# A change to a kernel

A Trainium2 kernel in raw Bass. Each change is traced through the code before it is run; then its result is given, and at the end why.

## The inputs

From the reference program:

~~~python
D_MODEL = 1024
BATCH = 1
SEQ = 1024
DEPTH = 1
DEC_BATCH = 1
DEC_SEQ = 64
PAST_LEN = 2048
CHUNK = 64
RET_HEADS = 4
RET_DK = 128
RET_DV = 128
RET_WIDTH = RET_HEADS * RET_DV
SB_HEADS = 8
SB_HEAD_DIM = 64
SB_WIDTH = SB_HEADS * SB_HEAD_DIM
MIX_WIDTH = RET_WIDTH + SB_WIDTH
IN_WIDTH = 2 * RET_HEADS * RET_DK + 2 * RET_WIDTH + 3 * SB_WIDTH
SB_BLOCK = 128
ROPE_BASE = 10000.0
N_GROUPS = 4
EXPERTS_PER_GROUP = 4
N_EXPERTS = N_GROUPS * EXPERTS_PER_GROUP
TOP_K_IN_GROUP = 2
D_EXPERT = 512
DEEPNORM_ALPHA = (2.0 * DEPTH) ** 0.25
DEEPNORM_BETA = (8.0 * DEPTH) ** -0.25
LN_EPS = 1e-5
kernel_name = 'hymba_retention_stickbreaking_hmoe_stream_step'
~~~

The reference program's inputs, by name, type and shape:

~~~text
x_prompt: float32 [1, 1024, 1024]
x_sample: float32 [1, 64, 1024]
cache_sb_k: float32 [1, 1, 8, 2048, 64]
cache_sb_v: float32 [1, 1, 8, 2048, 64]
state_ret: float32 [1, 1, 4, 128, 128]
c_prompt: float32 [1, 1024]
c_sample: float32 [1, 1024]
w_in: float32 [1, 1024, 3584]
w_out: float32 [1, 1024, 1024]
ret_norm_g: float32 [1, 512]
sb_norm_g: float32 [1, 512]
w_ada_mix: float32 [1, 1024, 3072]
b_ada_mix: float32 [1, 3072]
ln_mix_g: float32 [1, 1024]
ln_mix_b: float32 [1, 1024]
w_ada_ffn: float32 [1, 1024, 3072]
b_ada_ffn: float32 [1, 3072]
ln_ffn_g: float32 [1, 1024]
ln_ffn_b: float32 [1, 1024]
w_group: float32 [1, 1024, 4]
b_group: float32 [1, 4]
w_router: float32 [1, 1024, 16]
b_router: float32 [1, 16]
w_e_gate: float32 [1, 16, 1024, 512]
w_e_up: float32 [1, 16, 1024, 512]
w_e_down: float32 [1, 16, 512, 1024]
~~~

## The kernel

This version passes the check below. Parts that the changes do not touch are left out, as marked.

~~~python
from contextlib import ExitStack
import numpy as np
import concourse.bass as bass
from concourse import mybir
ALU = mybir.AluOpType
ACT = mybir.ActivationFunctionType
AX = mybir.AxisListType
F32 = mybir.dt.float32
BF16 = mybir.dt.bfloat16
I32 = mybir.dt.int32
P = 128
D = 1024
KC = D // P
SEQ = 1024
DEC = 64
PAST = 2048
TILES = SEQ // P + 1
LAST = TILES - 1
TOK = SEQ + DEC
RET_HEADS = 4
SB_HEADS = 8
PAIRS = SB_HEADS // 2
HD = 64
GROUPS = 4
EPG = 4
EXPERTS = 16
F = 512
FC = F // P
ALPHA = 2.0 ** 0.25
EPS = 1e-5
NEG = -1.0e30
CHUNK_SCALE = HD ** -0.5
MAX_BLOCKS = 33
LOG_GAMMA = np.log1p(-np.exp2(-5.0 - np.arange(RET_HEADS)))
STEPS_BEFORE = [0, 9, 18, 27, 39, 48, 57, 66]
C_IDENT = 0
C_CAUSAL = 128
C_NEG = C_CAUSAL + 128
C_NEGS = C_NEG + 128
C_GQ = C_NEGS + 64
C_GK = C_GQ + 4
C_TRI = C_GK + 4
C_FIRST = C_TRI + 128
C_VALID = C_FIRST + 4
C_LIMIT = C_VALID + TILES
C_MAIN = C_LIMIT + 8
C_COS = C_MAIN
C_SIN = C_COS + TILES * 64
C_END = C_SIN + TILES * 128
# ... lines 50 to 73 left out
    def __init__(self, eng, sem):
        self.eng, self.sem, self.n = eng, sem, 0
    def __call__(self, ins):
        ins.then_inc(self.sem, 1)
        self.n += 1
        self.eng.wait_ge(self.sem, self.n)
def rows_of(t):
    return P if t < LAST else DEC
# ... lines 82 to 94 left out
def stream_step(nc, a):
    (x_prompt, x_sample, cache_k, cache_v, state_ret, c_prompt, c_sample, w_in, w_out, ret_norm_g, sb_norm_g,
     w_ada_mix, b_ada_mix, ln_mix_g, ln_mix_b, w_ada_ffn, b_ada_ffn, ln_ffn_g, ln_ffn_b, w_group, b_group,
     w_router, b_router, w_e_gate, w_e_up, w_e_down, consts, y_prompt, y_sample, k_prompt, v_prompt,
     state_prompt, k_sample, v_sample, state_sample, mod_rows, x1_dram, h2_dram, y_dram) = a
    with ExitStack() as ctx:
        arena = ctx.enter_context(nc.sbuf_tensor("arena", [P, 53100], F32))
        psum = [ctx.enter_context(nc.psum_tensor(f"psum{i}", [P, 2, 512], F32)) for i in range(4)]
        def bank(i):
            return psum[i // 2][:, i % 2, :]
        def sem(name):
            return ctx.enter_context(nc.semaphore(name))
        top = [0]
        def region(n):
            off = top[0]
            top[0] += n
            return off
        def view(off, *dims, dt=F32):
            n = int(np.prod(dims))
            v = arena[:, off:off + n]
            if dt is not F32:
                v = v.bitcast(dt)
            names = "abcd"[:len(dims)]
            if len(dims) == 1:
                return v
            return v.rearrange(f"p ({' '.join(names)}) -> p {' '.join(names)}",
                               **{k: d for k, d in zip(names, dims)})
        r_const = region(C_MAIN)
        r_small = region(1550)
        r_tmp = region(2560)
        r_a = region(8704)
        r_w = region(8192)
        r_m = region(9216)
        r_sq = region(4352)
        r_b = region(17920)
        assert top[0] <= 53100, top[0]
        cst = view(r_const, C_MAIN)
        rot = view(r_sq, C_END - C_MAIN)
        ident = cst[:, C_IDENT:C_IDENT + 128]
        small = [r_small]
        def tiny(*dims, dt=F32):
            off = small[0]
            small[0] += int(np.prod(dims))
            assert small[0] <= r_small + 1550
            return view(off, *dims, dt=dt)
        half_ident = tiny(64).bitcast(BF16)
        half_neg = tiny(64).bitcast(BF16)
# ... lines 142 to 192 left out
        U = view(r_tmp, 2, 4, 128)
# ... lines 194 to 197 left out
        gate_sig = view(r_tmp, 2, 512)
# ... lines 199 to 233 left out
        s_op, s_ope, s_ve1, s_nm1, s_ve2, s_nm2 = [sem(n) for n in
            ("out_projected", "out_read", "ln_variance", "ln_shift", "ln0_variance", "ln0_shift")]
        s_xh, s_x1, s_h2a, s_h2 = sem("ln_applied"), sem("x1_ready"), sem("h_scaled"), sem("h2_ready")
# ... lines 237 to 241 left out
            ("counts_ready", "one_hots_ready", "lists_summed", "lists_ready")]
        s_e = [[sem(f"expert_{w}_in{i}") for w in ("gate", "up", "down")] for i in range(2)]
        s_edone = sem("expert_done")
        s_idx, s_hg, s_htr, s_hT = sem("index_ready"), sem("rows_gathered"), sem("rows_turned2"), sem("block_hT")
        s_gu, s_sg, s_g1, s_aT, s_yp, s_ye, s_ys = [sem(n) for n in
            ("gate_up_ready", "gate_sig", "gate_silu", "act_ready", "down_ready", "y_copied", "y_stored")]
        s_frow = sem("final_rows_in")
        s_y0 = [sem(f"y_gathered{t}") for t in range(TILES)]
        s_x1i = sem("x1_in")
        s_cve, s_crs, s_cnm, s_cxh, s_cg, s_cy = [sem(n) for n in
            ("fin_variance", "fin_first", "fin_shift", "fin_applied", "fin_gained", "fin_ready")]
        s_cacc, s_yo = sem("fin_sum"), sem("y_out")
        s_go = sem("queue_order")
        s_fill = sem("unused_rows_cleared")
        units = attention_units()
        NU = len(units)
# ... lines 258 to 263 left out
        N_OUT = n
# ... lines 265 to 276 left out
        NS = len(steps)
# ... lines 278 to 309 left out
        N_TURN = turn_no
        assert N_TURN == 27
        def ada_src(j):
            w = w_ada_mix if j < 6 else w_ada_ffn
            return w[0, :, (j % 6) * 512:(j % 6 + 1) * 512].rearrange("(k p) n -> p k n", p=P)
        def ret_pos(i):
            return i // 4, i % 4
        def gamma_chunk(t, h):
            return float(np.exp(LOG_GAMMA[h] * rows_of(t)))
# ... lines 319 to 338 left out
        def width(u):
            _, a_, i, tl, _, _ = units[u]
            return sum(64 if (i == LAST and t == 16) else 128 for t in tl)
        def scan_buf(u):
            if units[u][4]:
                return pf[:, first_no[u] % 3, :]
            return pc[:, cont_no[u] % 2, :]
# ... lines 346 to 348 left out
        x1 = view(r_b + 8192 + 4096, 2, D)
        h2 = view(r_b + 8192 + 6144, 2, D)
        h2T = view(r_b + 8192 + 8192, KC, P)
        ew = [[view(r_m, KC, F), view(r_m + 4096, KC, F), view(r_sq, FC, D)],
              [view(r_a, KC, F), view(r_a + 4096, KC, F), view(r_w, FC, D)]]
        rows8 = view(r_b, 4, D)
        hg = view(r_b + 4096, D)
        hTb = view(r_b + 5120, KC, P)
        aT = view(r_b + 6144, FC, P)
        sgb = view(r_b + 6656, 2, P)
        g1b = view(r_b + 6912, 2, P)
        yb = view(r_b + 7168, D)
        ya = [view(r_m + D * t, D) for t in range(TILES)]
        yc = [view(r_a + D * t if t < LAST else r_sq, D) for t in range(TILES)]
        x1c = [view(r_b + 8192 + D * t if t < 6 else r_w + 4096 + D * (t - 6), D) for t in range(TILES)]
        zero_rows = view(r_b + 16384, D)
        rt = [r_tmp]
        def rtiny(*dims, dt=F32):
            off = rt[0]
            rt[0] += int(np.prod(dims))
            assert rt[0] <= r_tmp + 2560
            return view(off, *dims, dt=dt)
# ... lines 371 to 400 left out
        slot_i = rtiny(2, 9, dt=I32)
        gi = rtiny(MAX_BLOCKS, dt=I32)
        tok_f = rtiny(9)
        place_oh = view(r_b, 18, P)
        past = view(r_b + 2304, 18, MAX_BLOCKS + 1)
        block_oh = view(r_b + 3072, 18, MAX_BLOCKS)
        block_tok = view(r_b + 3840, 18, MAX_BLOCKS)
        starts = view(r_b + 4608, MAX_BLOCKS + 1)
        places = view(r_b + 4672, P)
        starts_i = view(r_b + 4864, MAX_BLOCKS + 1, dt=I32)
        places_i = view(r_b + 4928, P, dt=I32)
        slot_block = view(r_b + 5120, 18)
        slot_place = view(r_b + 5184, 18)
        idc = rtiny(1, dt=I32)
        def weights_turned(act, u):
            _, _, i, tl, _, _ = units[u]
            b = bank(3 + u % 2).rearrange("p (t q) -> p t q", q=P)
            act.wait_ge(s_wt, u + 1)
            if u >= 3:
                act.wait_ge(s_pv, u - 2)
            n_full = len(tl) - (i == LAST and tl[-1] == 16)
            last = nc.scalar.activation(wT[:, u % 3, 0:n_full], b[:, 0:n_full], ACT.Copy)
            if n_full < len(tl):
                last = nc.scalar.activation(wT[0:64, u % 3, n_full], b[0:64, n_full], ACT.Copy)
            last.then_inc(s_wte, 1)
        def norm_scalars(step, G, r, col):
            c = slice(col, col + 1)
            step(G.tensor_tensor(ln_rstd[0:r, c], ln_ve[0:r, c], mhalf[0:r, 0:1], ALU.pow))
            step(G.tensor_tensor(ln_nmr[0:r, c], ln_mv[0:r, col, 0:1], ln_rstd[0:r, c], ALU.mult))
            return G.tensor_scalar(ln_nmr[0:r, c], ln_nmr[0:r, c], -1.0, None, ALU.mult)
        block = ctx.enter_context(nc.Block())
        @block.sync
        def _(sp):
# ... lines 434 to 444 left out
            def load_win(g):
                if g >= 2:
                    sp.wait_ge(s_proj, STEPS_BEFORE[g - 1])
                sp.dma_start(win[g % 2], w_in[0, :, col_of[g]:col_of[g] + 512].rearrange("(k p) n -> p k n", p=P)
                             ).then_inc(s_win[g % 2], 16)
            def load_ada(j):
                if j < 6:
                    sp.wait_ge(s_lt, 24)
                    sp.wait_ge(s_adat, 4)
                else:
                    sp.wait_ge(s_acc, 2 * (j - 5))
                sp.dma_start(ada_m[j % 2], ada_src(j)).then_inc(s_adaM[j % 2], 16)
                if j >= 6:
                    sp.wait_ge(s_rowo, 2 * (j - 5))
                b = (b_ada_mix if j < 6 else b_ada_ffn)[0:1, (j % 6) * 512:(j % 6 + 1) * 512]
                sp.dma_start(bias_row[0:1, j % 2], b).then_inc(s_bias[j % 2], 16)
# ... lines 461 to 496 left out
            def load_cache(pair):
                if pair:
                    sp.wait_ge(s_kt, 4 * pair)
                for hh in range(2):
                    sp.dma_start(kc[:, :, hh, :], cache_k[0, 0, 2 * pair + hh].rearrange("(t p) d -> p t d", p=P)
                                 ).then_inc(s_kc[0], 16)
                if pair:
                    sp.wait_ge(s_pv, per_pair * pair)
                for hh in range(2):
                    sp.dma_start(vc[:, :, hh, :], cache_v[0, 0, 2 * pair + hh].rearrange("(t p) d -> p t d", p=P)
                                 ).then_inc(s_kc[1], 16)
# ... lines 508 to 515 left out
            def mod_row(ada, s, part):
                return mod_rows[ada, s:s + 1, part * D:(part + 1) * D].to_broadcast([P, D])
# ... lines 518 to 523 left out
            def load_x(t):
                r = rows_of(t)
                if t >= 2:
                    sp.wait_ge(s_ve1, t - 1)
                src = x_prompt[0, t * P:t * P + r, :] if t < LAST else x_sample[0]
                sp.dma_start(xin[0:r, t % 2, :], src).then_inc(s_x5[t % 2], 16)
            def store_5(t):
                r = rows_of(t)
                sp.wait_ge(s_x1, t + 1)
                sp.dma_start(x1_dram[t * P:t * P + r, :], x1[0:r, t % 2, :]).then_inc(s_x1o[t % 2], 16)
                sp.wait_ge(s_h2, t + 1)
                sp.dma_start(h2_dram[t * P:t * P + r, :], h2[0:r, t % 2, :]).then_inc(s_h2o[t % 2], 16)
            load_x(0)
            load_x(1)
            def load_expert(e, k):
                for i, w in enumerate((w_e_gate, w_e_up, w_e_down)):
                    sp.dma_start(ew[k][i], w[0, e].rearrange("(k p) n -> p k n", p=P)).then_inc(s_e[k][i], 16)
            sp.wait_ge(s_mt, 24)
            load_expert(0, 0)
            for t in range(TILES):
                if t + 2 < TILES:
                    load_x(t + 2)
                store_5(t)
            sp.wait_ge(s_op, TILES)
            load_expert(1, 1)
            sp.wait_ge(s_lg, 9)
# ... lines 550 to 552 left out
            sp.wait_ge(s_h2o[1], 16 * 4)
            sp.wait_ge(s_h2, 9)
            sp.wait_ge(s_hg, 16)
            for slot, src in enumerate((mod_row(1, 0, 2), mod_row(1, 1, 2),
                                        ln_ffn_g[0].unsqueeze(0).to_broadcast([P, D]),
                                        ln_ffn_b[0].unsqueeze(0).to_broadcast([P, D]))):
                sp.dma_start(rows8[:, slot, :], src).then_inc(s_frow, 16)
            for t in range(TILES):
                r = rows_of(t)
                sp.dma_start(x1c[t][0:r], x1_dram[t * P:t * P + r, :]).then_inc(s_x1i, 16)
            sp.wait_ge(s_route, 1)
            total = sp.value_load(table[0:1, 16:17], min_val=1, max_val=MAX_BLOCKS - 1)
            with sp.Fori(total, MAX_BLOCKS) as b:
                sp.dma_start(y_dram[bass.ds(b * P, P), :], zero_rows).then_inc(s_fill, 16)
            with sp.Fori(1, EXPERTS // 2) as ee:
                for k in range(2):
                    sp.wait_ge(s_edone, 2 * ee + k - 1)
                    for i, w in enumerate((w_e_gate, w_e_up, w_e_down)):
                        src = w[0, bass.ds(2 * ee + k, 1)].rearrange("e (k p) n -> p (e k) n", p=P)
                        sp.dma_start(ew[k][i], src).then_inc(s_e[k][i], 16)
            for t in range(TILES):
                r = rows_of(t)
                sp.wait_ge(s_cy, t + 1)
                dst = y_prompt[0, t * P:t * P + r, :] if t < LAST else y_sample[0]
                sp.dma_start(dst, ya[t][0:r]).then_inc(s_yo, 16)
            sp.wait_ge(s_yo, 16 * TILES)
            sp.wait_ge(s_ko[0], 16 * 5)
# ... lines 580 to 582 left out
        def _(pe):
            pe_last = [None]
            def mm(*x, **y):
                pe_last[0] = nc.tensor.matmul(*x, **y)
                return pe_last[0]
# ... lines 588 to 701 left out
            def cache_turn(n):
                pair, q = n // 4, n % 4
                pe.wait_ge(s_kc[0], 32 * (pair + 1))
                if n:
                    pe.wait_ge(s_kte, n)
                for j in range(4):
                    last = nc.tensor.transpose(bank(7)[:, j * P:(j + 1) * P],
                                               kc[:, 4 * q + j].rearrange("p h d -> p (h d)"), ident)
                last.then_inc(s_kt, 1)
# ... lines 711 to 736 left out
            def wturn(u):
                _, _, i, tl, _, _ = units[u]
                pe.wait_ge(s_wm, u + 1)
                if u >= 2:
                    pe.wait_ge(s_wte, u - 1)
                for j, t in enumerate(tl):
                    r = 64 if (i == LAST and t == 16) else P
                    last = nc.tensor.transpose(bank(3 + u % 2)[0:r, j * P:(j + 1) * P],
                                               wgt[:, u % 3, j * P:j * P + r], ident)
                last.then_inc(s_wt, 1)
# ... lines 747 to 798 left out
            def h2_turned(t):
                r = rows_of(t)
                pe.wait_ge(s_h2, t + 1)
                if t:
                    pe.wait_ge(s_hte, t)
                for k in range(KC):
                    last = nc.tensor.transpose(psum[2][:, k // 4, (k % 4) * P:(k % 4) * P + r],
                                               h2[0:r, t % 2, k * P:(k + 1) * P], ident[0:r, 0:r])
                last.then_inc(s_ht, 1)
            def logits(t):
                r = rows_of(t)
                pe.wait_ge(s_hte, t + 1)
                if t == 0:
                    pe.wait_ge(s_router, 64)
                for k in range(KC):
                    last = mm(bank(6)[0:r, t * 20:t * 20 + 20], h2T[:, k, 0:r], router_w[:, k, :],
                              start=(k == 0), stop=(k == KC - 1))
                last.then_inc(s_lg, 1)
# ... lines 817 to 844 left out
            def block_turn(b):
                pe.wait_ge(s_hg, 16 * (b + 1))
                for k in range(KC):
                    last = nc.tensor.transpose(psum[1][:, k // 4, (k % 4) * P:(k % 4 + 1) * P],
                                               hg[:, k * P:(k + 1) * P], ident)
                last.then_inc(s_htr, 1)
            pe.wait_ge(s_route, 1)
            block_turn(0)
            with pe.Fori(0, EXPERTS // 2) as ee:
                for k in range(2):
                    first = pe.value_load(table[0:1, bass.ds(2 * ee + k, 1)], min_val=0, max_val=MAX_BLOCKS - 1)
                    end = pe.value_load(table[0:1, bass.ds(2 * ee + k + 1, 1)], min_val=1, max_val=MAX_BLOCKS - 1)
                    for i in range(3):
                        pe.wait_ge(s_e[k][i], 16 * ee + 16)
                    pe.sem_inc(s_go, 1)
                    with pe.Fori(first, end) as b:
                        pe.wait_ge(s_hT, b + 1)
                        for f in range(FC):
                            pe.wait_ge(s_aT, 4 * b + f + 1)
                            for w in range(2):
                                for c in range(KC):
                                    last = mm(bank(f % 2)[:, w * P:(w + 1) * P], ew[k][w][:, c, f * P:(f + 1) * P],
                                              hTb[:, c, :], start=(c == 0), stop=(c == KC - 1))
                            last.then_inc(s_gu, 1)
                        pe.wait_ge(s_hg, 16 * b + 32)
                        for c in range(KC):
                            last = nc.tensor.transpose(psum[1][:, c // 4, (c % 4) * P:(c % 4 + 1) * P],
                                                       hg[:, c * P:(c + 1) * P], ident)
                        last.then_inc(s_htr, 1)
                        pe.wait_ge(s_ye, b + 1)
                        for f in range(FC):
                            pe.wait_ge(s_aT, 4 * b + f + 3)
                            for hh in range(2):
                                last = mm(psum[2][:, hh, :], aT[:, f, :], ew[k][2][:, f, hh * 512:(hh + 1) * 512],
                                          start=(f == 0), stop=(f == FC - 1))
                        last.then_inc(s_yp, 1)
                    nc.tensor.transpose(bank(7)[0:64, 0:64], ident[0:64, 0:64], ident[0:64, 0:64]).then_inc(s_edone, 1)
        @block.scalar
        def _(act):
            A = nc.scalar.activation
            act.wait_ge(s_colv, 1)
            A(csig, colv[:, 0:16], ACT.Sigmoid).then_inc(s_csig, 1)
            for j in range(4):
                act.wait_ge(s_adap, j + 1)
                A(ada_rows[0:2, j * 512:(j + 1) * 512], bank(6 + j % 2)[0:2, :], ACT.Copy).then_inc(s_adae, 1)
            act.wait_ge(s_mod, 1)
            n = 0
# ... lines 892 to 899 left out
            def turned(n, g, t):
                r = rows_of(t)
                dst = (qhT, khT, None, None, None, skT)[g]
                act.wait_ge(s_tr, n + 1)
                b = bank(3 if n % 2 == 0 else 7)
                A(dst[:, :, t * P:t * P + r], b.rearrange("p (h c) -> p h c", h=4)[:, :, 0:r], ACT.Copy).then_inc(s_tre, 1)
# ... lines 906 to 965 left out
            def squares(v):
                pair, a_, i, _, _, _ = units[v]
                o = outs_before[v]
                act.wait_ge(s_ov, ov_after[o])
                r = rows_of(i)
                for hh in ((a_,) if i < LAST else (0, 1)):
                    h = 2 * pair + hh
                    if s_sq_n[0]:
                        act.wait_ge(s_sq, s_sq_n[0])
                    s_sq_n[0] += 1
                    A(sq_junk[0:r], mixed[0:r, i, 512 + h * 64:512 + h * 64 + 64], ACT.Square,
                      accum_out=sb_sq[0:r, i, h:h + 1]).then_inc(s_sq, 1)
# ... lines 978 to 1027 left out
            A(gsub, gsub, ACT.Exp).then_inc(s_rt2, 1)
            act.wait_ge(s_rt1, 2)
            A(dd, dd, ACT.Exp).then_inc(s_rt2, 1)
            act.wait_ge(s_route, 1)
            act.wait_ge(s_h2o[0], 80)
            act.wait_ge(s_h2o[1], 64)
            act.wait_ge(s_htr, 1)
            A(hTb.rearrange("p (a c) q -> p a (c q)", a=2), psum[1][:], ACT.Copy).then_inc(s_hT, 1)
            act.sem_inc(s_ye, 1)
            act.sem_inc(s_ys, 16)
            with act.Fori(0, EXPERTS // 2) as ee:
                for k in range(2):
                    first = act.value_load(table[0:1, bass.ds(2 * ee + k, 1)], min_val=0, max_val=MAX_BLOCKS - 1)
                    end = act.value_load(table[0:1, bass.ds(2 * ee + k + 1, 1)], min_val=1, max_val=MAX_BLOCKS - 1)
                    with act.Fori(first, end) as b:
                        for f in range(FC):
                            act.wait_ge(s_gu, 4 * b + f + 1)
                            act.wait_ge(s_g1, 4 * b + f + 1)
                            A(sgb[:, f % 2], bank(f % 2)[:, 0:P], ACT.Sigmoid).then_inc(s_sg, 1)
                        act.wait_ge(s_htr, b + 2)
                        A(hTb.rearrange("p (a c) q -> p a (c q)", a=2), psum[1][:], ACT.Copy).then_inc(s_hT, 1)
                        act.wait_ge(s_yp, b + 1)
                        act.wait_ge(s_ys, 16 * b + 16)
                        A(yb.rearrange("p (a c) -> p a c", a=2), psum[2][:], ACT.Copy).then_inc(s_ye, 1)
                        act.wait_ge(s_ye, b + 2)
                        act.dma_start(y_dram[bass.ds(b * P, P), :], yb).then_inc(s_ys, 16)
            for t in range(TILES + 2):
                if t < TILES:
                    r = rows_of(t)
                    act.wait_ge(s_y0[t], 32)
                    A(ya[t][0:r], ya[t][0:r], ACT.Copy, scale=w0[0:r, t:t + 1]).then_inc(s_crs, 1)
                v = t - 2
                if v >= 0:
# ... lines 1061 to 1065 left out
        def _(dve):
            V = nc.vector
            step = Steps(dve, s_dv)
            TT, TS, STT = V.tensor_tensor, V.tensor_scalar, V.scalar_tensor_tensor
            def done(ins, s, value):
                ins.then_inc(s, 1)
                dve.wait_ge(s, value)
# ... lines 1073 to 1083 left out
            def variance(src, r, dst):
                for hh in range(2):
                    step(V.bn_stats(stats[0:r, hh, :], src[:, hh * 512:(hh + 1) * 512]))
                step(V.bn_aggr(dst, stats[0:r].rearrange("p a b -> p (a b)")))
            def batch_ln(b, t0, t1_):
                dve.wait_ge(s_xb[b], 16)
                for t in range(t0, t1_):
                    variance(xt[0:rows_of(t), t, :], rows_of(t), mv[0:rows_of(t), t, :])
                r = rows_of(t0)
                done(TS(ve[0:r, t0:t1_], mv[0:r, t0:t1_, 1], EPS, None, ALU.add), s_ve, b + 1)
                dve.wait_ge(s_rstd, b + 1)
                step(STT(nmr[0:r, t0:t1_], mv[0:r, t0:t1_, 0], -1.0, rstd[0:r, t0:t1_], ALU.mult, ALU.mult))
                for t in range(t0, t1_):
                    x = xt[0:r, t, :]
                    done(TS(x, x, rstd[0:r, t:t + 1], nmr[0:r, t:t + 1], ALU.mult, ALU.add), s_xn, t + 1)
# ... lines 1099 to 1262 left out
            def variance_out(x, r, col, s, value):
                variance(x, r, ln_mv[0:r, col, :])
                done(TS(ln_ve[0:r, col:col + 1], ln_mv[0:r, col, 1:2], EPS, None, ALU.add), s, value)
# ... lines 1266 to 1293 left out
            def wide(v, n_=4):
                return v.unsqueeze(2).to_broadcast([P, 9, n_])
            def first_max(src, mx, dst):
                step(V.tensor_reduce(mx, src, AX.X, ALU.max))
                step(TT(eq, src, wide(mx), ALU.is_equal))
                step(TT(eq, eq, firsts, ALU.mult))
                step(V.tensor_reduce(eqm, eq, AX.X, ALU.max))
                step(TT(dst, eq, wide(eqm), ALU.is_equal))
# ... lines 1302 to 1359 left out
            done(V.tensor_copy(slot_i, sk_f), s_route, 1)
            dve.wait_ge(s_ids, 1)
            done(V.tensor_copy(gi, bank(2)[:, 0:MAX_BLOCKS]), s_gi, 1)
            dve.sem_inc(s_aT, 2)
            dve.sem_inc(s_g1, 2)
            with dve.Fori(0, EXPERTS // 2) as ee:
                for k in range(2):
                    first = dve.value_load(table[0:1, bass.ds(2 * ee + k, 1)], min_val=0, max_val=MAX_BLOCKS - 1)
                    end = dve.value_load(table[0:1, bass.ds(2 * ee + k + 1, 1)], min_val=1, max_val=MAX_BLOCKS - 1)
                    with dve.Fori(first, end) as b:
                        for f in range(FC):
                            dve.wait_ge(s_sg, 4 * b + f + 1)
                            TT(g1b[:, f % 2], sgb[:, f % 2], bank(f % 2)[:, 0:P], ALU.mult).then_inc(s_g1, 1)
                            dve.wait_ge(s_g1, 4 * b + f + 3)
                            TT(aT[:, f], g1b[:, f % 2], bank(f % 2)[:, P:2 * P], ALU.mult).then_inc(s_aT, 1)
                            dve.wait_ge(s_aT, 4 * b + f + 3)
            dve.wait_ge(s_frow, 64)
            dve.wait_ge(s_x1i, 16 * TILES)
            for t in range(TILES + 2):
                if t < TILES:
# ... lines 1380 to 1392 left out
        def _(pool):
            G = nc.gpsimd
# ... lines 1395 to 1427 left out
            for t in range(TILES + 1):
# ... lines 1429 to 1432 left out
                if v >= 0:
# ... lines 1434 to 1439 left out
                    step(G.tensor_tensor(h, h, rows5[0:r, 2 + s], ALU.mult))
                    G.tensor_tensor(h, h, rows5[0:r, 4 + s], ALU.add).then_inc(s_h2, 1)
            pool.wait_ge(s_h2, TILES)
            G.iota(starts_i, [[P, MAX_BLOCKS + 1]], base=0, channel_multiplier=0).then_inc(s_po, 1)
            G.iota(places_i, [[1, P]], base=0, channel_multiplier=0).then_inc(s_po, 1)
            step.n += 2
            pool.wait_ge(s_po, step.n)
            G.tensor_copy(starts, starts_i).then_inc(s_iota, 1)
            G.tensor_copy(places, places_i).then_inc(s_iota, 1)
            G.tensor_copy(tok_f, tok_i).then_inc(s_iota, 1)
            pool.wait_ge(s_route, 1)
# ... lines 1451 to 1457 left out
            with pool.Fori(1, total + 1) as b:
# ... lines 1459 to 1464 left out
                pool.indirect_dma_start(hg, None, h2_dram, bass.IndirectOffsetOnAxis(ap=idc[:, 0:1], axis=0)).then_inc(s_hg, 16)
            pool.wait_ge(s_fill, 16 * MAX_BLOCKS)
            pool.wait_ge(s_ys, 16 * total + 16)
            pool.sem_inc(s_go, 1)
            pool.wait_ge(s_edone, EXPERTS)
            pool.sem_inc(s_go, 1)
            def gather(t):
                r = rows_of(t)
                for kk, dst in enumerate((ya[t], yc[t])):
                    pool.indirect_dma_start(dst[0:r], None, y_dram,
                                            bass.IndirectOffsetOnAxis(ap=slot_i[0:r, kk, t:t + 1], axis=0)).then_inc(s_y0[t], 16)
            for t in range(3):
                gather(t)
            pool.wait_ge(s_frow, 64)
# ... lines 1479 to 1489 left out
def launch_shapes():
    return [("y_prompt", (1, SEQ, D)), ("y_sample", (1, DEC, D)), ("k_prompt", (1, 1, SB_HEADS, SEQ, HD)),
            ("v_prompt", (1, 1, SB_HEADS, SEQ, HD)), ("state_prompt", (1, 1, RET_HEADS, 128, 128)),
            ("k_sample", (1, 1, SB_HEADS, DEC, HD)), ("v_sample", (1, 1, SB_HEADS, DEC, HD)),
            ("state_sample", (1, 1, RET_HEADS, 128, 128))]
_INS = ['x_prompt', 'x_sample', 'cache_sb_k', 'cache_sb_v', 'state_ret', 'c_prompt', 'c_sample', 'w_in', 'w_out',
        'ret_norm_g', 'sb_norm_g', 'w_ada_mix', 'b_ada_mix', 'ln_mix_g', 'ln_mix_b', 'w_ada_ffn', 'b_ada_ffn',
        'ln_ffn_g', 'ln_ffn_b', 'w_group', 'b_group', 'w_router', 'b_router', 'w_e_gate', 'w_e_up', 'w_e_down']
def kernel(**inputs):
# ... lines 1499 to 1502 left out
    for name in _INS:
        arr = np.ascontiguousarray(inputs[name])
        arrays[f"in_{name}"] = arr
        args.append(nc.dram_tensor(f"in_{name}", arr.shape, mybir.dt.from_np(arr.dtype), kind="ExternalInput").ap())
    arrays["in_consts"] = shape_constants()
    args.append(nc.dram_tensor("in_consts", (P, C_END), F32, kind="ExternalInput").ap())
    for name, shape in launch_shapes():
        args.append(nc.dram_tensor(f"out_{name}", shape, F32, kind="ExternalOutput").ap())
    for name, shape, dt in (("mod_rows", (2, 2, 3 * D), F32), ("x1_rows", (TOK, D), F32), ("h2_rows", (TOK, D), F32),
                            ("expert_rows", (MAX_BLOCKS * P, D), F32)):
        args.append(nc.dram_tensor(name, shape, dt, kind="Internal").ap())
# ... lines 1514 to 1517 left out
~~~

## The check

Each version is built for the chip and then run in the instruction-level simulator with its race detector on. The run must end, and the outputs must be finite and agree with the reference within bounds. A version can fail by a data race, a semaphore race, a deadlock, NaN or inf, wrong values, a read of memory that it has not written, or a refusal by the build. The simulator fills memory that was never written with NaN and refuses most reads of bytes that still belong to an earlier tile.

## Change 1, to the kernel above

~~~diff
--- before.py
+++ after.py
@@ -6,6 +6,7 @@
 ACT = mybir.ActivationFunctionType
 AX = mybir.AxisListType
 F32 = mybir.dt.float32
+F32R = mybir.dt.float32r
 BF16 = mybir.dt.bfloat16
 I32 = mybir.dt.int32
 P = 128
@@ -31,6 +32,8 @@
 NEG = -1.0e30
 CHUNK_SCALE = HD ** -0.5
 MAX_BLOCKS = 33
+ARENA = 53104
+EXPERT_W = 2 * KC * F + FC * D
 LOG_GAMMA = np.log1p(-np.exp2(-5.0 - np.arange(RET_HEADS)))
 STEPS_BEFORE = [0, 9, 18, 27, 39, 48, 57, 66]
 C_IDENT = 0
@@ -98,7 +101,8 @@
      w_router, b_router, w_e_gate, w_e_up, w_e_down, consts, y_prompt, y_sample, k_prompt, v_prompt,
      state_prompt, k_sample, v_sample, state_sample, mod_rows, x1_dram, h2_dram, y_dram) = a
     with ExitStack() as ctx:
-        arena = ctx.enter_context(nc.sbuf_tensor("arena", [P, 53100], F32))
+        with nc.sbuf_tensor("arena", [P, ARENA], F32) as arena:
+            pass
         psum = [ctx.enter_context(nc.psum_tensor(f"psum{i}", [P, 2, 512], F32)) for i in range(4)]
         def bank(i):
             return psum[i // 2][:, i % 2, :]
@@ -119,15 +123,30 @@
                 return v
             return v.rearrange(f"p ({' '.join(names)}) -> p {' '.join(names)}",
                                **{k: d for k, d in zip(names, dims)})
-        r_const = region(C_MAIN)
-        r_small = region(1550)
+        r_const = region(608)
+        r_small = region(1552)
         r_tmp = region(2560)
         r_a = region(8704)
         r_w = region(8192)
         r_m = region(9216)
         r_sq = region(4352)
         r_b = region(17920)
-        assert top[0] <= 53100, top[0]
+        assert top[0] <= ARENA and C_MAIN <= 608, top[0]
+        split_places = [("low_odd", r_a, EXPERT_W), ("low_even", r_m, EXPERT_W), ("high", r_b, EXPERT_W),
+                        ("h_high", r_b + 12288, KC * P), ("h_low", r_b + 13312, KC * P),
+                        ("a_high", r_b + 14336, FC * P), ("a_low", r_b + 14848, FC * P)]
+        def named(places, dt):
+            named_ctx = ExitStack()
+            tensors, at = {}, 0
+            for name, off, n in places:
+                if off > at:
+                    named_ctx.enter_context(nc.sbuf_tensor(f"before_{name}", [P, off - at], F32))
+                tensors[name] = named_ctx.enter_context(nc.sbuf_tensor(name, [P, n], dt))
+                at = off + n
+            named_ctx.close()
+            return tensors
+        raw = named([("raw_odd", r_a, EXPERT_W), ("raw_even", r_m, EXPERT_W)], F32)
+        split = named(split_places, F32R)
         cst = view(r_const, C_MAIN)
         rot = view(r_sq, C_END - C_MAIN)
         ident = cst[:, C_IDENT:C_IDENT + 128]
@@ -135,7 +154,7 @@
         def tiny(*dims, dt=F32):
             off = small[0]
             small[0] += int(np.prod(dims))
-            assert small[0] <= r_small + 1550
+            assert small[0] <= r_small + 1552
             return view(off, *dims, dt=dt)
         half_ident = tiny(64).bitcast(BF16)
         half_neg = tiny(64).bitcast(BF16)
@@ -242,11 +261,13 @@
             ("counts_ready", "one_hots_ready", "lists_summed", "lists_ready")]
         s_e = [[sem(f"expert_{w}_in{i}") for w in ("gate", "up", "down")] for i in range(2)]
         s_edone = sem("expert_done")
-        s_idx, s_hg, s_htr, s_hT = sem("index_ready"), sem("rows_gathered"), sem("rows_turned2"), sem("block_hT")
-        s_gu, s_sg, s_g1, s_aT, s_yp, s_ye, s_ys = [sem(n) for n in
-            ("gate_up_ready", "gate_sig", "gate_silu", "act_ready", "down_ready", "y_copied", "y_stored")]
+        s_idx, s_hg, s_htr, s_hL = sem("index_ready"), sem("rows_gathered"), sem("rows_turned2"), sem("block_h_low")
+        s_hH, s_wH, s_wL = sem("block_h_high"), sem("weights_high"), sem("weights_low")
+        s_gu, s_sg, s_g1, s_a, s_at, s_aH, s_aL, s_yp, s_ye, s_ys = [sem(n) for n in
+            ("gate_up_ready", "gate_sig", "gate_silu", "act_ready", "act_turned", "act_high", "act_low",
+             "down_ready", "y_copied", "y_stored")]
         s_frow = sem("final_rows_in")
-        s_y0 = [sem(f"y_gathered{t}") for t in range(TILES)]
+        s_y0 = [sem(f"y_gathered{i}") for i in range(4)]
         s_x1i = sem("x1_in")
         s_cve, s_crs, s_cnm, s_cxh, s_cg, s_cy = [sem(n) for n in
             ("fin_variance", "fin_first", "fin_shift", "fin_applied", "fin_gained", "fin_ready")]
@@ -349,19 +370,30 @@
         x1 = view(r_b + 8192 + 4096, 2, D)
         h2 = view(r_b + 8192 + 6144, 2, D)
         h2T = view(r_b + 8192 + 8192, KC, P)
-        ew = [[view(r_m, KC, F), view(r_m + 4096, KC, F), view(r_sq, FC, D)],
-              [view(r_a, KC, F), view(r_a + 4096, KC, F), view(r_w, FC, D)]]
-        rows8 = view(r_b, 4, D)
-        hg = view(r_b + 4096, D)
-        hTb = view(r_b + 5120, KC, P)
-        aT = view(r_b + 6144, FC, P)
-        sgb = view(r_b + 6656, 2, P)
-        g1b = view(r_b + 6912, 2, P)
-        yb = view(r_b + 7168, D)
-        ya = [view(r_m + D * t, D) for t in range(TILES)]
-        yc = [view(r_a + D * t if t < LAST else r_sq, D) for t in range(TILES)]
-        x1c = [view(r_b + 8192 + D * t if t < 6 else r_w + 4096 + D * (t - 6), D) for t in range(TILES)]
-        zero_rows = view(r_b + 16384, D)
+        def weights(t, off=0):
+            return [t[:, off:off + 4096].rearrange("p (k n) -> p k n", k=KC),
+                    t[:, off + 4096:off + 8192].rearrange("p (k n) -> p k n", k=KC),
+                    t[:, off + 8192:off + 12288].rearrange("p (k n) -> p k n", k=FC)]
+        def chunk(w3, c):
+            if c < 4:
+                return w3[c % 2][:, :, c // 2 * 256:c // 2 * 256 + 256]
+            return w3[2][:, 2 * (c - 4):2 * (c - 4) + 2, :]
+        raw_w = [weights(raw[n]) for n in ("raw_even", "raw_odd")]
+        high_w = weights(split["high"])
+        low_w = [weights(split[n]) for n in ("low_even", "low_odd")]
+        rows8 = view(r_w + 3584, 4, D)
+        sg = view(r_w + 3584 + 4096, 2, 256)
+        h_high, h_low = [split[n][:].rearrange("p (k q) -> p k q", k=KC) for n in ("h_high", "h_low")]
+        a_high, a_low = [split[n][:].rearrange("p (k q) -> p k q", k=FC) for n in ("a_high", "a_low")]
+        h_high_f = split["h_high"][:].bitcast(F32).rearrange("p (a c) -> p a c", a=2)
+        a_high_f = split["a_high"][:].bitcast(F32).rearrange("p (k q) -> p k q", k=FC)
+        hg = view(r_b + 15360, D)
+        yb = view(r_b + 16384, D)
+        an = view(r_b + 17408, 2, 256)
+        zero_rows = view(r_m + EXPERT_W, D)
+        ya = [view(r_b + D * t, D) for t in range(TILES)]
+        yc = [view(r_a + D * t, D) for t in range(TILES)]
+        x1c = [view(r_m + D * t, D) for t in range(TILES)]
         rt = [r_tmp]
         def rtiny(*dims, dt=F32):
             off = rt[0]
@@ -401,16 +433,16 @@
         slot_i = rtiny(2, 9, dt=I32)
         gi = rtiny(MAX_BLOCKS, dt=I32)
         tok_f = rtiny(9)
-        place_oh = view(r_b, 18, P)
-        past = view(r_b + 2304, 18, MAX_BLOCKS + 1)
-        block_oh = view(r_b + 3072, 18, MAX_BLOCKS)
-        block_tok = view(r_b + 3840, 18, MAX_BLOCKS)
-        starts = view(r_b + 4608, MAX_BLOCKS + 1)
-        places = view(r_b + 4672, P)
-        starts_i = view(r_b + 4864, MAX_BLOCKS + 1, dt=I32)
-        places_i = view(r_b + 4928, P, dt=I32)
-        slot_block = view(r_b + 5120, 18)
-        slot_place = view(r_b + 5184, 18)
+        place_oh = view(r_w + 3584, 18, P)
+        past = view(r_w + 5888, 18, MAX_BLOCKS + 1)
+        block_oh = view(r_w + 6504, 18, MAX_BLOCKS)
+        block_tok = view(r_w + 7104, 18, MAX_BLOCKS)
+        starts = view(r_w + 7704, MAX_BLOCKS + 1)
+        places = view(r_w + 7740, P)
+        starts_i = view(r_w + 7868, MAX_BLOCKS + 1, dt=I32)
+        places_i = view(r_w + 7904, P, dt=I32)
+        slot_block = view(r_w + 8032, 18)
+        slot_place = view(r_w + 8052, 18)
         idc = rtiny(1, dt=I32)
         def weights_turned(act, u):
             _, _, i, tl, _, _ = units[u]
@@ -537,7 +569,7 @@
             load_x(1)
             def load_expert(e, k):
                 for i, w in enumerate((w_e_gate, w_e_up, w_e_down)):
-                    sp.dma_start(ew[k][i], w[0, e].rearrange("(k p) n -> p k n", p=P)).then_inc(s_e[k][i], 16)
+                    sp.dma_start(raw_w[k][i], w[0, e].rearrange("(k p) n -> p k n", p=P)).then_inc(s_e[k][i], 16)
             sp.wait_ge(s_mt, 24)
             load_expert(0, 0)
             for t in range(TILES):
@@ -557,9 +589,6 @@
                                         ln_ffn_g[0].unsqueeze(0).to_broadcast([P, D]),
                                         ln_ffn_b[0].unsqueeze(0).to_broadcast([P, D]))):
                 sp.dma_start(rows8[:, slot, :], src).then_inc(s_frow, 16)
-            for t in range(TILES):
-                r = rows_of(t)
-                sp.dma_start(x1c[t][0:r], x1_dram[t * P:t * P + r, :]).then_inc(s_x1i, 16)
             sp.wait_ge(s_route, 1)
             total = sp.value_load(table[0:1, 16:17], min_val=1, max_val=MAX_BLOCKS - 1)
             with sp.Fori(total, MAX_BLOCKS) as b:
@@ -569,7 +598,11 @@
                     sp.wait_ge(s_edone, 2 * ee + k - 1)
                     for i, w in enumerate((w_e_gate, w_e_up, w_e_down)):
                         src = w[0, bass.ds(2 * ee + k, 1)].rearrange("e (k p) n -> p (e k) n", p=P)
-                        sp.dma_start(ew[k][i], src).then_inc(s_e[k][i], 16)
+                        sp.dma_start(raw_w[k][i], src).then_inc(s_e[k][i], 16)
+            sp.wait_ge(s_edone, EXPERTS - 1)
+            for t in range(TILES):
+                r = rows_of(t)
+                sp.dma_start(x1c[t][0:r], x1_dram[t * P:t * P + r, :]).then_inc(s_x1i, 16)
             for t in range(TILES):
                 r = rows_of(t)
                 sp.wait_ge(s_cy, t + 1)
@@ -850,33 +883,46 @@
                 last.then_inc(s_htr, 1)
             pe.wait_ge(s_route, 1)
             block_turn(0)
+            def split_products(out, x_high, x_low, w_high, w_low, start, stop):
+                mm(out, x_high, w_high, start=start, stop=False)
+                mm(out, x_high, w_low, start=False, stop=False)
+                return mm(out, x_low, w_high, start=False, stop=stop)
             with pe.Fori(0, EXPERTS // 2) as ee:
                 for k in range(2):
                     first = pe.value_load(table[0:1, bass.ds(2 * ee + k, 1)], min_val=0, max_val=MAX_BLOCKS - 1)
                     end = pe.value_load(table[0:1, bass.ds(2 * ee + k + 1, 1)], min_val=1, max_val=MAX_BLOCKS - 1)
-                    for i in range(3):
-                        pe.wait_ge(s_e[k][i], 16 * ee + 16)
-                    pe.sem_inc(s_go, 1)
                     with pe.Fori(first, end) as b:
-                        pe.wait_ge(s_hT, b + 1)
+                        pe.wait_ge(s_hL, b + 1)
+                        for half in range(2):
+                            pe.wait_ge(s_wL, 12 * ee + 6 * k + 2 * half + 2)
+                            for w in range(2):
+                                cols = slice(half * 256, half * 256 + 256)
+                                for c in range(KC):
+                                    last = split_products(bank(half)[:, w * 256:w * 256 + 256], h_high[:, c, :],
+                                                          h_low[:, c, :], high_w[w][:, c, cols], low_w[k][w][:, c, cols],
+                                                          c == 0, c == KC - 1)
+                            last.then_inc(s_gu, 1)
+                        for half in range(2):
+                            pe.wait_ge(s_a, 2 * b + half + 1)
+                            for f in range(2):
+                                last = nc.tensor.transpose(bank(6)[:, (2 * half + f) * P:(2 * half + f + 1) * P],
+                                                           an[:, half, f * P:(f + 1) * P], ident)
+                            last.then_inc(s_at, 1)
+                            if half == 0:
+                                pe.wait_ge(s_hg, 16 * b + 32)
+                                for c in range(KC):
+                                    last = nc.tensor.transpose(psum[1][:, c // 4, (c % 4) * P:(c % 4 + 1) * P],
+                                                               hg[:, c * P:(c + 1) * P], ident)
+                                last.then_inc(s_htr, 1)
+                        pe.wait_ge(s_ye, b + 1)
+                        pe.wait_ge(s_wL, 12 * ee + 6 * k + 6)
                         for f in range(FC):
-                            pe.wait_ge(s_aT, 4 * b + f + 1)
-                            for w in range(2):
-                                for c in range(KC):
-                                    last = mm(bank(f % 2)[:, w * P:(w + 1) * P], ew[k][w][:, c, f * P:(f + 1) * P],
-                                              hTb[:, c, :], start=(c == 0), stop=(c == KC - 1))
-                            last.then_inc(s_gu, 1)
-                        pe.wait_ge(s_hg, 16 * b + 32)
-                        for c in range(KC):
-                            last = nc.tensor.transpose(psum[1][:, c // 4, (c % 4) * P:(c % 4 + 1) * P],
-                                                       hg[:, c * P:(c + 1) * P], ident)
-                        last.then_inc(s_htr, 1)
-                        pe.wait_ge(s_ye, b + 1)
-                        for f in range(FC):
-                            pe.wait_ge(s_aT, 4 * b + f + 3)
+                            if f % 2 == 0:
+                                pe.wait_ge(s_aL, 2 * b + f // 2 + 1)
                             for hh in range(2):
-                                last = mm(psum[2][:, hh, :], aT[:, f, :], ew[k][2][:, f, hh * 512:(hh + 1) * 512],
-                                          start=(f == 0), stop=(f == FC - 1))
+                                cols = slice(hh * 512, hh * 512 + 512)
+                                last = split_products(psum[2][:, hh, :], a_high[:, f, :], a_low[:, f, :],
+                                                      high_w[2][:, f, cols], low_w[k][2][:, f, cols], f == 0, f == FC - 1)
                         last.then_inc(s_yp, 1)
                     nc.tensor.transpose(bank(7)[0:64, 0:64], ident[0:64, 0:64], ident[0:64, 0:64]).then_inc(s_edone, 1)
         @block.scalar
@@ -1028,33 +1074,57 @@
             A(gsub, gsub, ACT.Exp).then_inc(s_rt2, 1)
             act.wait_ge(s_rt1, 2)
             A(dd, dd, ACT.Exp).then_inc(s_rt2, 1)
+            def high_parts(k, cs, loads=None):
+                for c in cs:
+                    if loads is not None and c in (0, 1, 4):
+                        act.wait_ge(s_e[k][min(c, 2)], loads)
+                    A(chunk(high_w, c), chunk(raw_w[k], c), ACT.Copy).then_inc(s_wH, 1)
+            act.wait_ge(s_h2, TILES)
+            high_parts(0, range(6), 16)
             act.wait_ge(s_route, 1)
             act.wait_ge(s_h2o[0], 80)
             act.wait_ge(s_h2o[1], 64)
             act.wait_ge(s_htr, 1)
-            A(hTb.rearrange("p (a c) q -> p a (c q)", a=2), psum[1][:], ACT.Copy).then_inc(s_hT, 1)
+            A(h_high.rearrange("p (a c) q -> p a (c q)", a=2), psum[1][:], ACT.Copy).then_inc(s_hH, 1)
             act.sem_inc(s_ye, 1)
             act.sem_inc(s_ys, 16)
-            with act.Fori(0, EXPERTS // 2) as ee:
+            def act_pair(ee, final):
                 for k in range(2):
+                    nxt, loads = 1 - k, 16 * ee + 16 + 16 * k
+                    follows = not (final and k == 1)
                     first = act.value_load(table[0:1, bass.ds(2 * ee + k, 1)], min_val=0, max_val=MAX_BLOCKS - 1)
                     end = act.value_load(table[0:1, bass.ds(2 * ee + k + 1, 1)], min_val=1, max_val=MAX_BLOCKS - 1)
                     with act.Fori(first, end) as b:
-                        for f in range(FC):
-                            act.wait_ge(s_gu, 4 * b + f + 1)
-                            act.wait_ge(s_g1, 4 * b + f + 1)
-                            A(sgb[:, f % 2], bank(f % 2)[:, 0:P], ACT.Sigmoid).then_inc(s_sg, 1)
+                        act.wait_ge(s_gu, 2 * b + 1)
+                        A(sg[:, 0], bank(0)[:, 0:256], ACT.Sigmoid).then_inc(s_sg, 1)
+                        if follows:
+                            with act.If(b + 1 == end):
+                                high_parts(nxt, (0, 1), loads)
+                        act.wait_ge(s_gu, 2 * b + 2)
+                        A(sg[:, 1], bank(1)[:, 0:256], ACT.Sigmoid).then_inc(s_sg, 1)
+                        for half in range(2):
+                            act.wait_ge(s_at, 2 * b + half + 1)
+                            A(a_high[:, 2 * half:2 * half + 2], bank(6)[:, half * 256:half * 256 + 256].rearrange(
+                                "p (f q) -> p f q", f=2), ACT.Copy).then_inc(s_aH, 1)
                         act.wait_ge(s_htr, b + 2)
-                        A(hTb.rearrange("p (a c) q -> p a (c q)", a=2), psum[1][:], ACT.Copy).then_inc(s_hT, 1)
+                        A(h_high.rearrange("p (a c) q -> p a (c q)", a=2), psum[1][:], ACT.Copy).then_inc(s_hH, 1)
+                        if follows:
+                            with act.If(b + 1 == end):
+                                high_parts(nxt, (2, 3))
                         act.wait_ge(s_yp, b + 1)
                         act.wait_ge(s_ys, 16 * b + 16)
                         A(yb.rearrange("p (a c) -> p a c", a=2), psum[2][:], ACT.Copy).then_inc(s_ye, 1)
                         act.wait_ge(s_ye, b + 2)
                         act.dma_start(y_dram[bass.ds(b * P, P), :], yb).then_inc(s_ys, 16)
+                    if follows:
+                        high_parts(nxt, (4, 5), loads)
+            with act.Fori(0, EXPERTS // 2 - 1) as ee:
+                act_pair(ee, False)
+            act_pair(EXPERTS // 2 - 1, True)
             for t in range(TILES + 2):
                 if t < TILES:
                     r = rows_of(t)
-                    act.wait_ge(s_y0[t], 32)
+                    act.wait_ge(s_y0[t % 4], 32 * (t // 4 + 1))
                     A(ya[t][0:r], ya[t][0:r], ACT.Copy, scale=w0[0:r, t:t + 1]).then_inc(s_crs, 1)
                 v = t - 2
                 if v >= 0:
@@ -1360,19 +1430,44 @@
             done(V.tensor_copy(slot_i, sk_f), s_route, 1)
             dve.wait_ge(s_ids, 1)
             done(V.tensor_copy(gi, bank(2)[:, 0:MAX_BLOCKS]), s_gi, 1)
-            dve.sem_inc(s_aT, 2)
-            dve.sem_inc(s_g1, 2)
-            with dve.Fori(0, EXPERTS // 2) as ee:
+            def low_parts(k, cs, before):
+                for c in cs:
+                    dve.wait_ge(s_wH, before + c + 1)
+                    TT(chunk(low_w[k], c), chunk(raw_w[k], c), chunk(high_w, c).bitcast(F32), ALU.subtract).then_inc(s_wL, 1)
+            h_low_2 = h_low.rearrange("p (a c) q -> p a (c q)", a=2)
+            low_parts(0, (0, 1, 2), 0)
+            dve.wait_ge(s_hH, 1)
+            TT(h_low_2, psum[1][:], h_high_f, ALU.subtract).then_inc(s_hL, 1)
+            low_parts(0, (3, 4, 5), 0)
+            def dve_pair(ee, final):
                 for k in range(2):
+                    nxt, before = 1 - k, 12 * ee + 6 * k + 6
+                    follows = not (final and k == 1)
                     first = dve.value_load(table[0:1, bass.ds(2 * ee + k, 1)], min_val=0, max_val=MAX_BLOCKS - 1)
                     end = dve.value_load(table[0:1, bass.ds(2 * ee + k + 1, 1)], min_val=1, max_val=MAX_BLOCKS - 1)
                     with dve.Fori(first, end) as b:
-                        for f in range(FC):
-                            dve.wait_ge(s_sg, 4 * b + f + 1)
-                            TT(g1b[:, f % 2], sgb[:, f % 2], bank(f % 2)[:, 0:P], ALU.mult).then_inc(s_g1, 1)
-                            dve.wait_ge(s_g1, 4 * b + f + 3)
-                            TT(aT[:, f], g1b[:, f % 2], bank(f % 2)[:, P:2 * P], ALU.mult).then_inc(s_aT, 1)
-                            dve.wait_ge(s_aT, 4 * b + f + 3)
+                        for half in range(2):
+                            dve.wait_ge(s_sg, 2 * b + half + 1)
+                            TT(an[:, half], sg[:, half], bank(half)[:, 0:256], ALU.mult).then_inc(s_g1, 1)
+                            dve.wait_ge(s_g1, 2 * b + half + 1)
+                            TT(an[:, half], an[:, half], bank(half)[:, 256:512], ALU.mult).then_inc(s_a, 1)
+                            if follows and half == 0:
+                                with dve.If(b + 1 == end):
+                                    low_parts(nxt, (0, 1), before)
+                        for half in range(2):
+                            dve.wait_ge(s_aH, 2 * b + half + 1)
+                            TT(a_low[:, 2 * half:2 * half + 2], bank(6)[:, half * 256:half * 256 + 256].rearrange(
+                                "p (f q) -> p f q", f=2), a_high_f[:, 2 * half:2 * half + 2], ALU.subtract).then_inc(s_aL, 1)
+                        dve.wait_ge(s_hH, b + 2)
+                        TT(h_low_2, psum[1][:], h_high_f, ALU.subtract).then_inc(s_hL, 1)
+                        if follows:
+                            with dve.If(b + 1 == end):
+                                low_parts(nxt, (2, 3), before)
+                    if follows:
+                        low_parts(nxt, (4, 5), before)
+            with dve.Fori(0, EXPERTS // 2 - 1) as ee:
+                dve_pair(ee, False)
+            dve_pair(EXPERTS // 2 - 1, True)
             dve.wait_ge(s_frow, 64)
             dve.wait_ge(s_x1i, 16 * TILES)
             for t in range(TILES + 2):
@@ -1440,6 +1535,7 @@
                     step(G.tensor_tensor(h, h, rows5[0:r, 2 + s], ALU.mult))
                     G.tensor_tensor(h, h, rows5[0:r, 4 + s], ALU.add).then_inc(s_h2, 1)
             pool.wait_ge(s_h2, TILES)
+            pool.wait_ge(s_op, TILES)
             G.iota(starts_i, [[P, MAX_BLOCKS + 1]], base=0, channel_multiplier=0).then_inc(s_po, 1)
             G.iota(places_i, [[1, P]], base=0, channel_multiplier=0).then_inc(s_po, 1)
             step.n += 2
@@ -1472,7 +1568,7 @@
                 r = rows_of(t)
                 for kk, dst in enumerate((ya[t], yc[t])):
                     pool.indirect_dma_start(dst[0:r], None, y_dram,
-                                            bass.IndirectOffsetOnAxis(ap=slot_i[0:r, kk, t:t + 1], axis=0)).then_inc(s_y0[t], 16)
+                                            bass.IndirectOffsetOnAxis(ap=slot_i[0:r, kk, t:t + 1], axis=0)).then_inc(s_y0[t % 4], 16)
             for t in range(3):
                 gather(t)
             pool.wait_ge(s_frow, 64)
~~~

### Trace

1. Hunks in order.
 - F32R, ARENA=53104 and EXPERT_W=12288 are added.
 - The arena context closes at once. `named` lays tensors over it: raw_odd/low_odd at r_a, raw_even/low_even at r_m, and F32R high, h_high, h_low, a_high, a_low in r_b.
 - r_const becomes 608 and r_small 1552.
 - Semaphores: s_hT and s_aT go; s_hL, s_hH, s_wH, s_wL, s_a, s_at, s_aH and s_aL come; s_y0 shrinks from 9 to 4.
 - rows8, sg, hg, yb, an, zero_rows, ya, yc and x1c move; the routing scratch moves to r_w+3584.
 - SP: expert loads go to raw_w, and the x1c loads move behind s_edone 15.
 - PE: three products per chunk into banks 0 and 1, transposes of `an` into bank 6, down products into banks 4 and 5.
 - ACT makes high parts and DVE makes low parts.
 - Pool: one wait on s_op, and gather semaphores taken modulo 4.

2. Space. Offsets: r_const 0, r_small 608, r_tmp 2160, r_a 4720, r_w 13424, r_m 21616, r_sq 30832, r_b 35184, end 53104. That is 212416 bytes per partition against about 208 KiB, so it fits with about 400 bytes spare. Every named offset is a multiple of 8 words, so padding tensors reproduce the offsets.
 - raw_odd covers 4720..17008 and raw_even 21616..33904.
 - zero_rows covers 33904..34928, below 35184.
 - high ends at 47472, h_high at 48496, h_low at 49520, a_high at 50032, a_low at 50544, hg at 51568, yb at 52592 and `an` at 53104. These are disjoint.
 - rows8 covers 17008..21104 and sg 21104..21616.

3. Routing scratch: place_oh ends at r_w+5888, past at 6500, block_oh at 7098, block_tok at 7698, starts at 7738, places at 7868, starts_i at 7902, places_i at 8032, slot_place at 8070. No overlap among them. The iota into r_w could meet the out projection; `pool.wait_ge(s_op, TILES)` closes that. rows8 overwrites them only after `sp.wait_ge(s_hg, 16)`, as it did in the old placement.

4. Weight counts. chunk() gives 0 gate half 0, 1 up half 0, 2 and 3 the other halves, 4 and 5 down. PE at ee=0, k=0 waits s_wL 2, 4, 6; at k=1 it waits 8, 10, 12; at ee=7, k=1 it waits 92, 94, 96. Producers: `before = 12 * ee + 6 * k + 6` for the next expert, with six increments each; the final one makes none. The total is 96. Loads: k=0 asks s_e[1] for 16*ee+16, and k=1 asks s_e[0] for 16*ee+32. Both agree with SP.

5. Could the single `high` buffer be overwritten early? Chunks 0 and 1 follow s_gu 2b+1 on the last block, 2 and 3 follow s_gu 2b+2, and 4 and 5 follow s_yp b+1. Each is after its last PE reader. The low part is written in place over raw, after s_wH, in the other parity's buffer. The reload waits on s_edone of that parity's previous expert. Closed.

6. An expert with no blocks would skip the two If bodies and leave s_wL short. The table's making is left out; `min_val=1` on the end entry requires a block for expert 0. No finding rests here.

7. Block data. For b=0, PE waits s_hL 1. DVE writes h_low after s_hH 1, and h_high only after ACT saw s_htr 1. For the next block, ACT overwrites h_high after s_htr b+2, which PE issues behind the gate and up products. psum[1] is rewritten after s_hL. Banks 0 and 1: the up group's start clears bits of a gate group that has already stopped, and data survive. PE writes bank 0 again only after s_hL b+2, which DVE posts behind both `an` products. Closed.

8. Bank 6. PE at b: half 0 writes columns 0:256 and posts s_at 2b+1. Then come the `hg` transposes, then `pe.wait_ge(s_a, 2 * b + half + 1)` with half=1, and columns 256:512 of the same bank. Does anything make PE wait for readers of half 0? ACT reads `bank(6)[:, half * 256:half * 256 + 256]` after s_at 2b+1 and posts s_aH 2b+1; DVE reads the same columns after that. PE waits on s_aL only later, before the down products.

9. Values at b=0: s_a reaches 2 when DVE finishes the second `an` product, before DVE waits on s_aH. So PE may write the second half once s_a=2, while ACT is still in its half 0 copy and DVE's half 0 subtract has not begun. s_hg 32 does not name either reader.
 On an expert's last block, ACT has two more high copies ahead of the second sigmoid, and that sigmoid is ahead of s_a 2, so those copies do not separate the pair.
 The hg transposes between only spend time. Nothing orders PE's write with ACT's read or DVE's read in bank 6.

10. A second pair in that bank: ACT's half 1 read needs s_at 2b+2, and DVE's half 0 subtract needs s_aH 2b+1. These two reads are also unordered. The Trainium skill's PSUM page says a collision goes by bank and quadrant, that disjoint columns do not help, and that two different engines reading also collide. All 128 partitions are used by each, so all quadrants meet.

11. A lesser place: h_high and h_low lie on x1's two slots (r_b+12288..14336). The x1 stores of t=7 and t=8 read those slots. ACT's printed waits are s_h2o 80 and 64, not s_x1o. The h2 stores come later on the same queue; the Trainium skill's DMA page says a later descriptor's completion implies earlier ones finished reading on that engine. Other waits are left out; open, but weaker.

12. Tail: x1c in r_m waits s_edone 15, when expert 14 is done. ya over `high` and yc over low_odd wait s_edone 16. s_y0[t%4] expects 32, 64 and 96; the later gathers' gates are left out. Closed as far as printed.

13. Forecast: the split arithmetic, layout and counts hold, and no wait chain on PE, ACT and DVE is circular. What is met first is bank 6 shared by two halves with PE writing one while ACT or DVE reads the other, possible in every block of every expert. Whether the detector tracks the bank or only the bytes decides how surely it is reported; a data race is the likelier result.

Verdict before the run: it fails with a data race (chance of passing: 38 in 100).

### Result

The version failed with a data race.

~~~text
PsumBankConflict: PSUM bank conflict (core 0): PE WRITE(psum3) and the earlier Activation READ(psum3) both use PSUM bank 6, partitions 0-31, and nothing orders them: the earlier instruction is Activation instruction #671 and engine PE is only synchronized with Activation instructions through #670.
Prior Instruction I-5840 : ACT Activation wait:S[act_turned]>=R[Activation_tmp_5817] out=[dt.float32r@a_high_set:[[512, 128], [1, 256]]] in=[dt.float32@psum3_set:[[1024, 128], [1, 256]], 0, 1, 0] func=ActivationFunctionType.Copy  update:S[act_high]++1
Current Instruction I-3829 :  PE Matmult wait:S[act_ready]>=R[PE_tmp_3826] out=[dt.float32@psum3_set+256:[[1024, 128], [1, 128]]] in=[dt.float32@arena_set:[[53104, 128], [1, 128]], dt.float32@arena_set+52848:[[53104, 128], [1, 128]]] start_tensor_calc=True stop_tensor_calc=True is_transpose=True tile_size=(128, 128) tile_position=(0, 0) 
~~~

## Trying a fix

Steps 8 to 10 found this fault: PE Matmult I-3829, the half 1 transpose of `an` at `psum3_set+256`, meets Activation I-5840, instruction #671, which reads half 0 of bank 6 into `a_high`. PE is synchronized with Activation only through #670.

~~~diff
--- before.py
+++ after.py
@@ -906,5 +906,5 @@
                             pe.wait_ge(s_a, 2 * b + half + 1)
                             for f in range(2):
-                                last = nc.tensor.transpose(bank(6)[:, (2 * half + f) * P:(2 * half + f + 1) * P],
+                                last = nc.tensor.transpose(bank(6 + half)[:, f * P:(f + 1) * P],
                                                            an[:, half, f * P:(f + 1) * P], ident)
                             last.then_inc(s_at, 1)
@@ -1105,5 +1105,5 @@
                         for half in range(2):
                             act.wait_ge(s_at, 2 * b + half + 1)
-                            A(a_high[:, 2 * half:2 * half + 2], bank(6)[:, half * 256:half * 256 + 256].rearrange(
+                            A(a_high[:, 2 * half:2 * half + 2], bank(6 + half)[:, 0:256].rearrange(
                                 "p (f q) -> p f q", f=2), ACT.Copy).then_inc(s_aH, 1)
                         act.wait_ge(s_htr, b + 2)
@@ -1457,5 +1457,5 @@
                         for half in range(2):
                             dve.wait_ge(s_aH, 2 * b + half + 1)
-                            TT(a_low[:, 2 * half:2 * half + 2], bank(6)[:, half * 256:half * 256 + 256].rearrange(
+                            TT(a_low[:, 2 * half:2 * half + 2], bank(6 + half)[:, 0:256].rearrange(
                                 "p (f q) -> p f q", f=2), a_high_f[:, 2 * half:2 * half + 2], ALU.subtract).then_inc(s_aL, 1)
                         dve.wait_ge(s_hH, b + 2)
~~~

Half 1 moves to bank 7, so both unordered pairs use different banks. PE waits `s_aL` 2b+2 before its last down products, hence before reusing either bank or writing the `s_edone` transpose in bank 7. No count or SBUF space changes. The first use of bank 7 follows routing and both `an` products. Remaining risks are the conditional weight copies, empty experts and the left-out gather gates; the message came from the block loop, so later code is less tested. Chance of passing: 80 in 100.

The patched version passed the check.

The patch cures the fault: each half now has its own bank in all three places. No wait is added and none of the change is given up; it takes up bank 7, which in the expert loops held only the `s_edone` transpose. The pass covers the block loop and the tail on the check's inputs, but the patched version was not run on a chip.

## Why change 1 failed

The deciding rule is in the message and on the Trainium skill's PSUM page alike: a conflict goes by bank and quadrant, so disjoint columns do not help.

Before the change no activation passed through PSUM a second time: DVE wrote `aT` straight to SBUF, and PE's `pe.wait_ge(s_aT, 4 * b + f + 1)` held back its reuse of bank 0 or 1.

A chip would be harmed if the accesses overlapped: the page gives `PSUM_COLLISION` and wrong data for the colliding read.

The trace in hindsight. Steps 8 and 9 decided it: they show that `s_a` does not cover ACT's copy of half 0.

Step 7's "DVE writes h_low after s_hH 1, and h_high only after" can be read as giving both writes to DVE. ACT writes h_high, by `A(h_high.rearrange("p (a c) q -> p a (c q)", a=2), psum[1][:], ACT.Copy)`. Its closure holds.

The result settles step 13's doubt: the detector tracks the bank. Step 10's second pair was unordered in bank 6 too; no message names it, and the patched version separates it by bank.

Step 6 leaned on the left-out table, and step 11 stayed open on left-out waits. The patched version keeps both places unchanged, and the check raised nothing there.

To carry over. When a change stages two halves through the same quadrants of one PSUM bank, check that the producer's wait for the second half covers every other engine's read of the first, since disjoint columns of one bank still collide. Follow the semaphore back to the instruction that posts it and see whether every such read is ordered before that instruction.
